# A change to a kernel

A Trainium2 kernel in raw Bass. Each change is traced through the code before it is run; then its result is given, and at the end why.

## The inputs

From the reference program:

~~~python
D_MODEL = 1024
BATCH = 1
SEQ = 256
DEPTH = 1
DEC_BATCH = 8
DEC_SEQ = 1
PAST_LEN = 1024
PAGE_SIZE = 128
HEAD_DIM = 64
A_HEADS = 8
A_WIDTH = A_HEADS * HEAD_DIM
A_DECAY_RANK = 64
A_ICLR_RANK = 64
A_GATE_RANK = 128
A_GN_EPS = 64e-5
B_HEADS = 8
B_KV_HEADS = 2
B_GROUP = B_HEADS // B_KV_HEADS
B_WIDTH = B_HEADS * HEAD_DIM
KV_WIDTH = B_KV_HEADS * HEAD_DIM
CMP_BLOCK = 32
CMP_HIDDEN = 128
SEL_BLOCK = 64
SEL_RATIO = SEL_BLOCK // CMP_BLOCK
TOP_N = 16
WINDOW = 512
Q_BLOCK = 128
FORCE_SCORE = 1e4
N_BUCKETS = 32
MAX_EXACT = N_BUCKETS // 2
MAX_DISTANCE = 1024
N_EXPERTS = 32
TOP_K = 4
D_FF = 1024
SWIGLU_ALPHA = 1.702
SWIGLU_LIMIT = 7.0
MOE_CHUNK = 128
NORM_EPS = 1e-6
NEG_INF = -1e30
A_COLS = (A_WIDTH, A_WIDTH, A_WIDTH, A_DECAY_RANK, A_ICLR_RANK, A_GATE_RANK)
A_PROJ = 3 * A_WIDTH + A_DECAY_RANK + A_ICLR_RANK + A_GATE_RANK
B_PROJ = B_WIDTH + 6 * KV_WIDTH + 3 * B_HEADS
GATE_PROJ = 2 * D_MODEL
MIX_COLS = (A_PROJ, B_PROJ, GATE_PROJ)
~~~

The reference program's inputs, by name, type and shape:

~~~text
x_prompt: float32 [1, 256, 1024]
x_sample: float32 [8, 1, 1024]
cache_cmp_kv: float32 [1, 80, 128, 2, 2, 64]
cache_sel_kv: float32 [1, 80, 128, 2, 2, 64]
state_win_kv: float32 [1, 8, 512, 2, 2, 64]
state_rwkv: float32 [1, 8, 8, 64, 64]
state_rwkv_shift: float32 [1, 8, 1792]
page_table: int32 [8, 8]
norm_attn: float32 [1, 1024]
w_in: float32 [1, 1024, 5144]
mu_shift: float32 [1, 1792]
w0: float32 [1, 512]
w_decay_up: float32 [1, 64, 512]
a0: float32 [1, 512]
w_iclr_up: float32 [1, 64, 512]
w_gate_up: float32 [1, 128, 512]
k_k: float32 [1, 512]
k_a: float32 [1, 512]
r_k: float32 [1, 8, 64]
ln_x_w: float32 [1, 512]
ln_x_b: float32 [1, 512]
pe_cmp_k: float32 [1, 32, 64]
pe_cmp_v: float32 [1, 32, 64]
w_cmp_k1: float32 [1, 2048, 128]
w_cmp_k2: float32 [1, 128, 64]
w_cmp_v1: float32 [1, 2048, 128]
w_cmp_v2: float32 [1, 128, 64]
rel_bias: float32 [32, 8]
w_br_a: float32 [1, 512, 1024]
w_br_b: float32 [1, 512, 1024]
w_out: float32 [1, 1024, 1024]
norm_ffn: float32 [1, 1024]
w_router: float32 [1, 1024, 32]
b_router: float32 [1, 32]
w_up: float32 [1, 32, 1024, 2048]
b_up: float32 [1, 32, 2048]
w_down: float32 [1, 32, 1024, 1024]
b_down: float32 [1, 32, 1024]
norm_final: float32 [1024]
~~~

## The kernel

This version passes the check below. Parts that the changes do not touch are left out, as marked.

~~~python
import math
from contextlib import ExitStack
import numpy as np
import concourse.bass as bass
from concourse import mybir
F32 = mybir.dt.float32
BF16 = mybir.dt.bfloat16
I32 = mybir.dt.int32
U32 = mybir.dt.uint32
ALU = mybir.AluOpType
ACT = mybir.ActivationFunctionType
AX = mybir.AxisListType.X
P = 128
D = 1024
KD = D // P
TP, TS = 256, 8
T = TP + TS
TILES = [(0, P), (P, P), (TP, TS)]
# ... lines 19 to 24 left out
NORM_EPS, GN_EPS = 1e-6, 64e-5
NPAGE, PAGE, NB = 8, 128, 8
PAST = NPAGE * PAGE
NEG = -1e30
SCALE = HD ** -0.5
NEXP, TOPK, FF = 32, 4, 1024
# ... lines 31 to 33 left out
SLOTS = 64
MORE = 16
# ... lines 36 to 42 left out
NPRM = _r
# ... lines 44 to 78 left out
def build(nc, a, o, scratch):
    ctx = ExitStack()
    with ctx:
        stage_sems = []
        def sem(name, lasting=False):
            s = nc.alloc_semaphore(name)
            if not lasting:
                stage_sems.append(s)
            return s
# ... lines 88 to 91 left out
        def sb(stack, name, shape, dt=F32, side=None):
            return stack.enter_context(nc.sbuf_tensor(name, shape, dt, side=side))
        def at(name, shape, place, dt=F32):
            return nc.alloc_sbuf_tensor_at(name, shape, dt, offset=place)
        class Signal:
            def __init__(self, name, lasting=False):
                self.sem, self.n = sem(name, lasting), 0
        def stepper(eng, chain):
            def step(ins, signal=None):
                s = signal or chain
                s.n += 1
                ins.then_inc(s.sem, 1)
                eng.wait_ge(s.sem, s.n)
            return step
        act_chain, dve_chain, pool_chain = (Signal(n + "_step", lasting=True) for n in ("act", "dve", "pool"))
        psum = ctx.enter_context(nc.psum_tensor("bank", [P, 8, 512], F32))
# ... lines 108 to 112 left out
        gain = sb(ctx, "ffn_gain", [P, D])
        R = {}
        after = P
# ... lines 116 to 140 left out
        def slot_of(k):
            return pairs[k // 2][:, k % 2, :]
# ... lines 143 to 176 left out
        def cmp_weights(sp, dst, late, done, paced=False):
# ... lines 178 to 218 left out
        def project(ps, ar, q, wc, av, br, vt, ktt, r, k, v):
            with nc.Block() as block, ExitStack() as st:
# ... lines 221 to 245 left out
                sq, ms, root, xn_ok = sem("squares"), sem("mean_squares"), sem("roots"), sem("xn_ready")
# ... lines 247 to 300 left out
                def _(act):
# ... lines 302 to 309 left out
                    def squares(i, t):
                        n = TILES[t][1]
                        sq_tmp = flat(br)[:, 0:D] if i % 2 == 0 else flat(br)[:, D:2 * D]
                        act.wait_ge(x_in[t], 16)
                        if i == 2:
                            act.wait_ge(sq, 1)
                        nc.scalar.activation(sq_tmp[0:n], x[0:n, t, :], ACT.Square, accum_out=ss[0:n, t:t + 1]).then_inc(sq, 1)
                    def rooted(i, t):
                        n = TILES[t][1]
                        act.wait_ge(ms, i + 1)
                        nc.scalar.activation(ss[0:n, t:t + 1], ss[0:n, t:t + 1], ACT.Sqrt).then_inc(root, 1)
# ... lines 321 to 376 left out
                def _(dve):
# ... lines 378 to 380 left out
                    def mean(i, t):
                        n = TILES[t][1]
                        dve.wait_ge(sq, i + 1)
                        ts_(ss[0:n, t:t + 1], ss[0:n, t:t + 1], 1.0 / D, NORM_EPS, ALU.mult, ALU.add).then_inc(ms, 1)
                    def scaled(i, t):
                        n = TILES[t][1]
                        dve.wait_ge(root, i + 1)
                        step(nc.vector.reciprocal(ss[0:n, t:t + 1], ss[0:n, t:t + 1]))
                        ts_(x[0:n, t, :], x[0:n, t, :], ss[0:n, t:t + 1], None, ALU.mult).then_inc(xn_ok, 1)
# ... lines 390 to 470 left out
                def _(pe):
# ... lines 472 to 533 left out
                    for i in range(6):
                        t0, n = TILES[i // 2]
# ... lines 536 to 566 left out
        def rwkv_chunks(ar, q, bk, wc, av, br, vt, ktt, r, v):
            with nc.Block() as block, ExitStack() as st:
                L, X, Y, AK, RK = (sb(st, "m_" + n, [P, 16, HD]) for n in ("L", "X", "Y", "AK", "RK"))
# ... lines 570 to 576 left out
                n, half = TS * 8, HD // 2
                sS, vec, val, s_in, wkv_out = (C[z] for z in ("sS", "vec", "val", "s_in", "wkv_out"))
                m_c, m_a, m_b = sem("at_bt_done"), sem("bt_rows_done"), sem("kt_rows_done")
                l_ok, y_ok, x_ok, rb_ok, ak_ok, rk_ok = (Signal("m_%s_ready" % z) for z in ("L", "Y", "X", "RB", "AK", "RK"))
# ... lines 581 to 584 left out
                nd, ne, sd, s_ok = sem("add_done"), sem("add_ready"), sem("step_done"), Signal("state_ready")
# ... lines 586 to 592 left out
                def _(sp):
                    heads = lambda t: t.rearrange("b (h d) -> (b h) d", h=8)
                    rows = lambda t, i: t.rearrange("b h i j -> (b h) (i j)")[:, half * HD * i:half * HD * (i + 1)]
# ... lines 596 to 646 left out
                def _(dve):
# ... lines 648 to 650 left out
                    pair = lambda b, j: psum[:, b:b + 2, :].rearrange("p a (m c f) -> p (a m) c f", m=4, c=2)[:, :, j, :]
# ... lines 652 to 706 left out
                def _(pe):
# ... lines 708 to 775 left out
                    def added(lo, lh, rh, start, ok):
# ... lines 777 to 801 left out
                    for c in range(1, 4):
# ... lines 803 to 807 left out
                        for m in range(4):
                            for gs in halves_of:
                                lo = HD * (4 * (c % 2) + m)
# ... lines 811 to 814 left out
                        for m in range(4):
                            for gs in halves_of:
                                lo = HD * (4 * (c % 2) + m)
# ... lines 818 to 829 left out
        def attend():
            with ExitStack() as st:
                sel = sb(st, "sel_rows", [P, NB, 2, 4, 256])
                rows = sb(st, "sel_row_ids", [P, 16], U32)
# ... lines 834 to 849 left out
        def compress(sel, rows, qg, yb, B0, B1, gtok, bin_):
            with nc.Block() as block, ExitStack() as st:
# ... lines 852 to 861 left out
                n_h, half = TS * 8, HD // 2
# ... lines 863 to 865 left out
                eps = sb(st, "gn_eps", [P, 1])
                sqr, aff, eps_ok = (sem("gn_" + z) for z in ("squares", "affine", "eps"))
# ... lines 868 to 896 left out
                    b = scratch["bias"].tensor
# ... lines 898 to 926 left out
                def _(act):
# ... lines 928 to 956 left out
                    for kv in range(2):
                        for g in range(2):
                            nc.scalar.activation(gl[:, kv, g, :], banks[4 + 2 * kv + g][:, 0:T], ACT.Gelu_apprx_tanh,
                                                 bias=peb[:, kv:kv + 1]).then_inc(gl_ok, 1)
# ... lines 961 to 1109 left out
        def attend_prompt(sel, rows, qg, yb, B0, B1, gtok, sc_, sel_in, bin_):
            with nc.Block() as block, ExitStack() as st:
# ... lines 1112 to 1136 left out
                    sp.dma_start(sc_["bias"], bass.AP(scratch["bias"].tensor, ZERO, [[0, 16], [NX, 8], [1, PAST + 1]])).then_inc(sc_["in"], 16)
                    sp.wait_ge(cin, 16)
                @block.gpsimd
                def _(pool):
# ... lines 1141 to 1150 left out
                    for s in range(NB):
                        pool.wait_ge(mtd, s + 1)
                        for c in range(2):
                            pool.indirect_dma_start(sel[:, s, c].rearrange("p r n -> p (r n)"), None, src,
                                                    bass.IndirectOffsetOnAxis(ap=rows[:, 2 * s + c:2 * s + c + 1], axis=0)).then_inc(sel_in[s], 16)
                @block.scalar
                def _(act):
                    def gate(t):
                        act.wait_ge(mtd, t + 1)
                        nc.scalar.activation(gT[:, t, :], gate_bank(t)[:, 0:T], ACT.Tanh, scale=0.5).then_inc(mte, 1)
# ... lines 1161 to 1165 left out
                    for i, (h, tt) in enumerate(units):
                        nk = P * (tt + 1)
                        act.wait_ge(se_, i + 1)
                        for br in range(2):
                            ins = nc.scalar.activation(s_sb[:, i % 2, br, 0:nk], s_sb[:, i % 2, br, 0:nk], ACT.Exp,
                                                       bias=mx[:, i, br:br + 1], accum_out=den[:, i, br:br + 1])
# ... lines 1172 to 1177 left out
                        nc.scalar.activation(pTs[:, i % 2, 0:2 * nk], banks[2 + i % 2][:, 0:2 * nk], ACT.Copy).then_inc(te, 1)
                    gate(tile_beside[15])
                @block.vector
                def _(dve):
# ... lines 1182 to 1207 left out
                    def scores(i):
                        h, tt = units[i]
                        nk = P * (tt + 1)
                        bias = (B0, B1)[tt][:, h, ::-1][:, None, :].to_broadcast([P, 2, nk])
# ... lines 1212 to 1242 left out
                def _(pe):
# ... lines 1244 to 1314 left out
                    for i in range(16):
                        lo, n = (0, KD) if i < 8 else (KD // 2 * (i % 2), KD // 2)
# ... lines 1317 to 1323 left out
        def attend_samples(sel, qg, yb, B1, sc_, sel_in, br_in):
            with nc.Block() as block, ExitStack() as st:
                Q, bias, const, c_in = (sc_[z] for z in ("Q", "bias", "const", "in"))
# ... lines 1327 to 1336 left out
                ss, sw, PTc = b1[:, 0:PAST + 1], b1[:, PAST + 1:PAST + 514], b1[:, PAST + 514:PAST + 514 + P]
# ... lines 1338 to 1351 left out
                sexp, ptd, pte_a, pte_d, pv, y_ok, yt, ybt, ybe = (
                    sem("s_" + n) for n in ("exp", "p_turned", "pT_act", "pT_dve", "pv", "y_ready", "y_turned", "yb_turned", "yb_ready"))
# ... lines 1354 to 1372 left out
                def _(act):
# ... lines 1374 to 1377 left out
                    for u in by_act:
# ... lines 1379 to 1382 left out
                        if u == 5:
                            act.wait_ge(cx, 1)
                            nc.scalar.activation(sc[:], sc[:], ACT.Exp, bias=mx[:, 0:1], accum_out=den[:, 0:1]).then_inc(cexp, 1)
                    act.wait_ge(sx, 1)
                    nc.scalar.activation(ss, ss, ACT.Exp, bias=mx[:, 1:2], accum_out=den[:, 1:2]).then_inc(sexp, 1)
                    act.wait_ge(sx, 2)
                    nc.scalar.activation(sw, sw, ACT.Exp, bias=mx[:, 2:3], accum_out=den[:, 2:3]).then_inc(sexp, 1)
# ... lines 1390 to 1396 left out
                def _(dve):
# ... lines 1398 to 1466 left out
                    nc.vector.reduce_sum(y[:], parts.rearrange("p a d -> p d a"), axis=AX).then_inc(y_ok, 1)
                @block.tensor
                def _(pe):
# ... lines 1470 to 1473 left out
                    mmul(banks[0][:, 2 * P:2 * P + 24], one_b, sc_["gtok"][0:TS, 2, :], start=True, stop=True).then_inc(own_d, 1)
# ... lines 1475 to 1555 left out
                    pe.wait_ge(y_ok, 1)
# ... lines 1557 to 1559 left out
        def merge(sel, br_in):
            with nc.Block() as block, ExitStack() as st:
# ... lines 1562 to 1606 left out
                def _(act):
                    nc.scalar.activation(root_w[:], ident[:, 0:1], ACT.Sqrt)
                    for m in range(KD):
                        act.wait_ge(od, m + 1)
                        nc.scalar.activation(xT[:, m, :], banks[m % 2][:, 0:T], ACT.Copy, scale=0.5).then_inc(oe, 1)
                    act.wait_ge(partd, 1)
                    nc.scalar.activation(part[:, 0, :], banks[2][:, 0:T], ACT.Copy).then_inc(part_a, 1)
# ... lines 1614 to 1674 left out
        B, S = {}, {}
# ... lines 1676 to 1693 left out
        def route(st):
# ... lines 1695 to 1698 left out
            ss, top_d = sb(st, "ffn_ss", [P, 3]), sb(st, "top_below", [P, 3, TOPK])
# ... lines 1700 to 1706 left out
            part, slot, ocol, first = (sb(st, "rt_" + n, [P, 3, TOPK]) for n in ("part", "slot", "ocol", "first"))
# ... lines 1708 to 1720 left out
            ms, root, h_ok, td, te, lgd, rkd = (sem("rt_" + n) for n in (
                "ms", "root", "h_ready", "turned", "x_ready", "logits", "ranks"))
            more_ok, more_tab, more_rows = (sem("rt_more_" + n) for n in ("cells", "table", "rows"))
            own_ok, first_d, first_ok = (sem("rt_first_" + n) for n in ("pick", "summed", "rows"))
# ... lines 1725 to 1729 left out
            def act_routes(act):
                act.wait_ge(ms, 2)
                nc.scalar.activation(ss[:], ss[:], ACT.Sqrt).then_inc(root, 1)
                nc.scalar.activation(warm[:], ident[:, 0:1], ACT.Exp)
                def rows_out(i):
                    t, n, cols = i // 2, TILES[i // 2][1], slice(512 * (i % 2), 512 * (i % 2) + 512)
                    act.wait_ge(td, i + 1)
                    nc.scalar.activation(x[0:n, t, cols], row_banks[i][0:n, :], ACT.Copy).then_inc(te, 1)
                    if i == 0:
                        act.wait_ge(rst_ok, 1)
                    nc.scalar.activation(h[0:n, t, cols], row_banks[i][0:n, :], ACT.Copy, scale=ss[0:n, t:t + 1]).then_inc(h_ok, 1)
                    if i % 2:
                        t0 = TILES[t][0]
                        act.wait_ge(h_ok, i + 1)
                        act.dma_start(scratch["h"][t0:t0 + n, :], h[0:n, t, :]).then_inc(S["rows_stored"], 16)
# ... lines 1745 to 1751 left out
                nc.scalar.activation(B["x0"], banks[4], ACT.Copy).then_inc(first_ok, 1)
            def dve_routes(dve):
# ... lines 1754 to 1761 left out
                ts_(ss[:, 0:2], means(0, 2, P), NORM_EPS, None, ALU.add).then_inc(ms, 1)
                ts_(ss[0:TS, 2:3], means(2, 3, TS), NORM_EPS, None, ALU.add).then_inc(ms, 1)
                dve.wait_ge(root, 1)
                nc.vector.reciprocal(ss[:], ss[:]).then_inc(rst_ok, 1)
# ... lines 1766 to 1800 left out
                dve.wait_ge(S["x_turned"], 1)
# ... lines 1802 to 1856 left out
            def pool_routes_more(pool):
                pool.wait_ge(more_rows, 1)
            def pe_routes_more(pe):
# ... lines 1860 to 1866 left out
            def pe_routes(pe):
# ... lines 1868 to 1874 left out
                for i in range(6):
                    t0, n = TILES[i // 2]
# ... lines 1877 to 1907 left out
                mm.then_inc(S["x_turned"], 1)
# ... lines 1909 to 1917 left out
        def expert_tiles(B, S, st, sp_routes, pool_routes, act_routes, dve_routes, pe_routes, gains, dve_routes_more, pool_routes_more, pe_routes_more):
            early_banks = ((2, 7), (2, 4), (0, 2), (0, 3), (1, 5), (1, 6))
            late_banks = ((2, 4), (2, 2), (0, 3), (0, 5), (1, 0), (1, 1))
            LATE = 16
            linear_ok = sem("ex_linear_ready")
            root_in = sb(st, "root_table", [P, 1])
            names = ("w", "x_in", "x_turned", "xT", "up", "g", "lin", "sig", "l", "h", "h_turned", "hT", "down", "y_ready", "comb", "idx", "pick", "tw", "back", "added")
            w_in, x_in, x_turned, xT_ready, up_done, g_ready, lin_ready, sig_ready, l_ok, h_ready, h_turned, hT_ready, \
# ... lines 1926 to 1935 stand in the diff
                with eng.If((more_of(eng) if count is None else count) > 0):
                    if routes_more is not None:
                        routes_more(eng)
                    tile(0, eng.value_load(over[0:1, MORE:MORE + 1], min_val=0, max_val=NEXP - 1), True)
                    with eng.Fori(1, MORE) as c:
                        tile(c, eng.value_load(over[0:1, bass.ds(c + MORE, 1)], min_val=0, max_val=NEXP - 1), False)
            with nc.Block() as block:
                @block.sync
                def _(sp):
                    sp_routes(sp)
                    def up(e, wait, parts=range(4), first_free=False):
                        for q in parts:
                            if first_free and q == 0:
                                sp.wait_ge(S["up_used"], 1)
                            elif wait and q < 3:
                                sp.wait_ge(S["up_used"], 3 * (e - 1) + q + 1)
                            elif wait:
                                sp.wait_ge(S["up_done"], e)
                            sp.dma_start(pairs[q][:],
                                         a["w_up"][0][bass.ds(e, 1), 256 * q:256 * q + 256, :].rearrange("e (p c) n -> (e p) c n", c=2)
                                         ).then_inc(ring_in[2 * q], 16)
                    def down(e, half, wait):
                        for j in range(2):
                            slot = 8 + 4 * half + 2 * j
                            if wait and j < 1:
                                sp.wait_ge(S["down_used"], 1 * (e - 2) + j + 1)
                            elif wait:
                                sp.wait_ge(S["down_done"], e - 1)
                            sp.dma_start(pairs[slot // 2][:],
                                         a["w_down"][0][bass.ds(e, 1), 512 * j:512 * j + 512, :].rearrange("e (p b c) n -> (e p) b (c n)", b=2, c=2)
                                         ).then_inc(ring_in[slot], 16)
                    up(1, True, (1, 2, 3))
                    up(2, True, first_free=True)
# ... lines 1969 to 1989 stand in the diff
                    sp.wait_ge(win_copied, 16)
                    sp.wait_ge(outs.sem, outs.n)
                @block.gpsimd
                def _(pool):
                    step = stepper(pool, pool_chain)
                    last_row = pool.to_reg(2 * T - 1)
                    def gather(e, n, wait):
                        if wait:
                            pool.wait_ge(S["x_in"], 16 * (e - 1))
                        nc.gpsimd.tensor_copy(B["si"][:], src_row[:, bass.ds(e, 1)]).then_inc(S["idx"], 1)
                        pool.wait_ge(S["idx"], n)
                        if wait:
                            pool.wait_ge(S["x_turned"], e)
                        pool.nop(nofuse=True)
                        pool.indirect_dma_start(B["xg"][:], None, halves(scratch["h"]), bass.IndirectOffsetOnAxis(ap=B["si"][:, 0:1], axis=0),
                                                bounds_check=last_row, oob_is_err=False).then_inc(S["x_in"], 16)
                    pool_routes(pool)
# ... lines 2007 to 2025 stand in the diff
                    def turned_h(e):
                        act.wait_ge(S["h_turned"], e + 1)
                        nc.scalar.activation(B["hT"][:].rearrange("p a b -> p (a b)"), banks[7][:], ACT.Copy).then_inc(S["hT_ready"], 1)
                    def sigmoid(e):
                        act.wait_ge(S["g_ready"], e + 1)
                        nc.scalar.activation(B["sig"][:], B["g"][:], ACT.Sigmoid, scale=1.702).then_inc(S["sig_ready"], 1)
                    def rows(e, wait):
                        act.wait_ge(S["down_done"], e + 1)
                        if wait:
                            act.wait_ge(S["comb"], 3 * e)
                        nc.scalar.activation(B["y"][:], banks[4][:], ACT.Copy).then_inc(S["y_ready"], 1)
                    sigmoid(0)
                    turned_h(0)
                    sigmoid(1)
                    rows(0, False)
                    with act.Fori(2, LATE) as e:
                        turned_h(e - 1)
                        sigmoid(e)
# ... lines 2044 to 2056 stand in the diff
                        nc.scalar.activation(B["sig"][:], B["g"][:], ACT.Sigmoid, scale=1.702).then_inc(sig_ready, 1)
                        act.wait_ge(h_turned, c + 1)
                        copy(B["hT"][:].rearrange("p a b -> p (a b)"), banks[7]).then_inc(hT_ready, 1)
# ... lines 2060 to 2079 stand in the diff
                    dve_routes(dve)
                    def gained_x(e):
                        dve.wait_ge(S["x_turned"], e + 1)
                        gains(banks[6])
                    def back(e):
                        nc.vector.tensor_copy(B["tw"][:], slot_tw[:, bass.ds(e, 1), :].rearrange("p c j -> p (c j)")).then_inc(S["tw_read"], 1)
                        dve.wait_ge(S["tw_read"], e + 1)
                        nc.vector.tensor_scalar(B["back"][:], B["iota"][:], B["tw"][:, 0:1], B["tw"][:, 1:2], ALU.is_equal, ALU.mult).then_inc(S["back_ready"], 1)
                    def adds(e, wait, to):
                        if wait:
                            dve.wait_ge(S["added"], 6 * e)
                        for i, (t, bank) in enumerate(to):
                            n = TILES[t][1]
                            dve.wait_ge(S["comb"], 3 * e + i // 2 + 1)
                            dst = x[0:n, t, 512 * (i % 2):512 * (i % 2) + 512]
                            nc.vector.tensor_tensor(dst, banks[bank][0:n, :], dst, ALU.add).then_inc(S["added"], 1)
                    def pick_upper(e):
                        nc.vector.tensor_copy(B["pick_up"][:], B["pick"][:, bass.ds(e, 1)].to_broadcast([2 * NEXP, SLOTS])).then_inc(S["pick_up"], 1)
# ... lines 2098 to 2104 stand in the diff
                        dve.wait_ge(S["g_ready"], e + 1)
                        dve.wait_ge(S["u_read"], e + 1)
                        nc.vector.scalar_tensor_tensor(lin[:], lin[:], 1.0, g[:], ALU.add, ALU.mult).then_inc(linear_ok, 1)
# ... lines 2108 to 2114 stand in the diff
                    gained_x(1)
                    tile(1)
                    gained_x(2)
                    pick_lower(1)
                    adds(0, False, early_banks)
                    back(1)
# ... lines 2121 to 2147 stand in the diff
                        nc.vector.tensor_copy(B["pick_up"][:], B["pick"][:, bass.ds(e, 1)].to_broadcast([2 * NEXP, SLOTS])).then_inc(pick_ok, 1)
                        dve.wait_ge(x_turned, c + 1)
                        for k in range(2):
                            ks = slice(SLOTS * k, SLOTS * k + SLOTS)
# ... lines 2152 to 2165 left out
                        nc.vector.tensor_scalar(B["back"][:], B["iota"][:], B["tw"][:, 0:1], B["tw"][:, 1:2], ALU.is_equal, ALU.mult).then_inc(back_ok, 1)
                        dve.wait_ge(comb_ok, c + 1)
                        for i, (t, bank) in enumerate(sums):
                            n = TILES[t][1]
                            dst = x[0:n, t, 512 * (i % 2):512 * (i % 2) + 512]
# ... lines 2171 to 2197 stand in the diff
                    def turn_x(e, back=False):
                        pe.wait_ge(S["x_in"], 16 * e)
                        if back:
                            pe.wait_ge(S["added"], 6 * (e - 2))
                        for k in range(4):
                            mm = nc.tensor.transpose(banks[6][:, P * k:P * k + P], B["xg"][:, 256 * (k // 2):256 * (k // 2) + 256].rearrange("s (p c) -> s c p", c=2)[:, k % 2, :], ident)
                        mm.then_inc(S["x_turned"], 1)
                    def turn_h(e):
                        pe.wait_ge(S["h_ready"], e + 1)
                        for k in range(4):
                            mm = nc.tensor.transpose(banks[7][:, P * k:P * k + P], B["h"][:].rearrange("s (p c) -> s c p", c=4)[:, k, :], ident)
                        mm.then_inc(S["h_turned"], 1)
                    def comb(e, wait, to, read=None):
                        pe.wait_ge(S["y_ready"], e + 1)
                        pe.wait_ge(S["back_ready"], e + 1)
                        if wait:
                            pe.wait_ge(S["added"], 6 * e)
                        for i, (t, bank) in enumerate(to):
                            if bank == 0:
                                pe.wait_ge(S["u_read"], read)
                            hs = slice(SLOTS * (i % 2), SLOTS * (i % 2) + SLOTS)
                            mm = mmul(banks[bank], B["back"][hs, P * t:P * t + P], B["y"][hs, :], start=True, stop=True)
                            if i % 2:
                                mm.then_inc(S["comb"], 1)
                    def up(e, wait, back, late=False, first_pair=None, e_ninth=False):
                        if late:
                            pe.wait_ge(S["added"], 6 * (e - 1))
# ... lines 2225 to 2227 left out
                        for n in (0, 2, 1, 3):
                            lo, es = SLOTS * (n % 2), slice(NEXP * (n // 2), NEXP * (n // 2) + NEXP)
                            mmul(banks[n // 2][lo:lo + SLOTS, :], B["pick_up"][es, :], B["bias"][es, 512 * n:512 * n + 512], start=True, stop=False)
                        pe.wait_ge(S["xT_ready"], e + 1)
                        for k in range(KD):
                            if back and k == 2:
                                comb(e - 2, back > 1, early_banks)
                            if back and k == 4:
                                pe.wait_ge(S["added"], 6 * (e - 2) + 1)
                            if wait and not late and k == 4:
                                turn_h(e - 1)
                            if first_pair is not None and k == 0:
# ... lines 2240 to 2244 left out
                            for n in range(4):
                                lo = SLOTS * (n % 2)
                                mm = mmul(banks[n // 2][lo:lo + SLOTS, :], B["xT"][:, k % 4, SLOTS * (k // 4):SLOTS * (k // 4) + SLOTS],
                                          (ninth[:, k, :] if e_ninth and k < 2 else slot_of(k))[:, 512 * n:512 * n + 512], start=False, stop=(k == KD - 1))
                            if k % 2 and k < KD - 1:
# ... lines 2250 to 2256 stand in the diff
                            pe.wait_ge(S["added"], 6 * (e - 1) + 1)
                        pe.wait_ge(S["pick_down"], e + 1)
# ... lines 2259 to 2264 stand in the diff
                                k = 4 * j + c
                                for n in range(2):
                                    mm = mmul(banks[4][SLOTS * n:SLOTS * n + SLOTS, :], B["hT"][:, k % 4, SLOTS * (k // 4):SLOTS * (k // 4) + SLOTS],
                                              slot_of(8 + 4 * half + 2 * j + c // 2)[:, D * (c % 2) + 512 * n:D * (c % 2) + 512 * n + 512], start=False, stop=(k == KD - 1))
                            if j < 1:
                                mm.then_inc(S["down_used"], 1)
                        mm.then_inc(S["down_done"], 1)
                    pe_routes(pe)
                    up(0, False, 0, False, ring_in[0])
                    turn_x(1)
                    up(1, True, 0, False, S["ninth_in"], True)
                    turn_x(2)
                    down(0, 0, 0, False)
                    up(2, True, 1)
                    turn_x(3, True)
                    down(1, 0, 1, True)
# ... lines 2281 to 2312 stand in the diff
                        mm.then_inc(x_turned, 1)
                        pe.wait_ge(xT_ready, c + 1)
                        pe.wait_ge(pick_ok, c + 1)
                        pe.wait_ge(w_in, 256 * (c + 1))
                        for n in range(4):
                            lo = SLOTS * (n % 2)
                            for k in range(KD):
                                mmul(banks[n // 2][lo:lo + SLOTS, :], B["xT"][:, k % 4, SLOTS * (k // 4):SLOTS * (k // 4) + SLOTS],
                                     slot_of(k)[:, 512 * n:512 * n + 512], start=(k == 0), stop=False)
                            mm = mmul(banks[n // 2][lo:lo + SLOTS, :], B["pick_up"][0:NEXP, :], B["bias"][0:NEXP, 512 * n:512 * n + 512], start=False, stop=True)
# ... lines 2323 to 2327 left out
                        pe.wait_ge(hT_ready, c + 1)
                        for n in range(2):
                            lo = SLOTS * n
                            for k in range(KD):
                                mmul(banks[4][lo:lo + SLOTS, :], B["hT"][:, k % 4, SLOTS * (k // 4):SLOTS * (k // 4) + SLOTS],
                                     slot_of(8 + k // 2)[:, D * (k % 2) + 512 * n:D * (k % 2) + 512 * n + 512], start=(k == 0), stop=False)
                            mm = mmul(banks[4][lo:lo + SLOTS, :], B["pick_up"][0:NEXP, :], B["bias"][0:NEXP, 2 * FF + 512 * n:2 * FF + 512 * n + 512], start=False, stop=True)
                        mm.then_inc(down_done, 1)
                        pe.wait_ge(y_ready, c + 1)
                        pe.wait_ge(back_ok, c + 1)
                        for i, (t, bank) in enumerate(sums):
# ... lines 2339 to 2346 stand in the diff
        clear_semaphores()
        expert_buffers()
        experts()
        bridge.close()
CONST_NAMES = ("c_masks", "c_carry", "c_hot", "c_cmp_seen", "c_cols", "c_samples", "c_numbers", "c_rank", "c_dest", "c_pick")
SCRATCH = [("rwkv_in", (6, TS, 512), F32), ("rwkv_out", (TS, 512), F32),
           ("bias", (8, NX), F32), ("h", (T, D), F32)]
# ... lines 2354 to 2377 left out
~~~

## The check

Each version is built for the chip and then run in the instruction-level simulator with its race detector on. The run must end, and the outputs must be finite and agree with the reference within bounds. A version can fail by a data race, a semaphore race, a deadlock, NaN or inf, wrong values, a read of memory that it has not written, or a refusal by the build. The simulator fills memory that was never written with NaN and refuses most reads of bytes that still belong to an earlier tile. The race detector takes semaphore waits and drains, with what follows from them, as order. Queue order serves between TensorE's matmuls and transposes, except in the row-tile case below; on another engine it does not order a compute instruction's write after an earlier compute instruction's read, whatever the distance. It also counts as data races, when nothing orders them, two engines on one PSUM bank and 32-partition quadrant, reads included; two matmuls from different row tiles of one tiling mode into one bank and quadrant; and two Pool instructions in which different Q7 cores both read or both write the same 16 partitions, the cores being counted from each operand's start partition. A wait on an engine's compute instruction covers its earlier compute instructions. Most reads of SBUF or PSUM bytes last written under another tensor's name are refused, padding included.

## Change 1, to the kernel above

~~~diff
--- before.py
+++ after.py
@@ -1926,10 +1926,10 @@
                 down_done, y_ready, comb_ok, idx, pick_ok, tw_read, back_ok, added = (sem("more_" + n) for n in names)
             y = B["y"]
             sums = ((0, 2), (0, 3), (1, 5), (1, 6), (2, 7), (2, 0))
-            sq_out, z = ([slot_of(3 * i + t)[:, 0:D] for t in range(3)] for i in range(2))
-            ss = sb(st, "final_ss", [P, 3])
-            sq, ms, root, y_ok = (sem("fin_" + n) for n in ("squares", "ms", "root", "y_ready"))
-            x_ok = Signal("fin_x_ready")
+            sq_out, z = [slot_of(t)[:, 0:D] for t in range(3)], slot_of(3)[0:TS, 0:D]
+            ss, eps = sb(st, "final_ss", [P, 3]), sb(st, "final_eps", [P, 1])
+            sq, root, z_ok, s_ok, eps_ok = (sem("fin_" + n) for n in ("squares", "roots", "sample_gained", "sample_scale", "eps"))
+            y_ok = [sem(f"fin_y_ready{t}") for t in range(3)]
             def more_of(eng):
                 return eng.value_load(over[0:1, 0:1], min_val=0, max_val=MORE)
             def each(eng, tile, count=None, routes_more=None):
@@ -1969,21 +1969,25 @@
                     down(2, 0, True)
                     up(3, True)
                     down(3, 1, True)
-                    with sp.Fori(2, NEXP // 2) as pair:
-                        for half in range(2):
-                            up(2 * pair + half, True)
-                            down(2 * pair + half, half, True)
+                    def pairs_of_experts(lo, hi):
+                        with sp.Fori(lo, hi) as pair:
+                            for half in range(2):
+                                up(2 * pair + half, True)
+                                down(2 * pair + half, half, True)
                     def further(c, e, first):
-                        if not first:
-                            sp.wait_ge(down_done, c)
                         for k in range(8):
                             sp.dma_start(slot_of(k), a["w_up"][0][bass.ds(e, 1), P * k:P * k + P, :].rearrange("e p n -> (e p) n")).then_inc(w_in, 16)
                             sp.dma_start(slot_of(8 + k // 2)[:, D * (k % 2):D * (k % 2) + D],
                                          a["w_down"][0][bass.ds(e, 1), P * k:P * k + P, :].rearrange("e p n -> (e p) n")).then_inc(w_in, 16)
-                    sp.wait_ge(S["down_done"], NEXP)
-                    each(sp, further)
-                    for t, (t0, n) in enumerate(TILES):
-                        sp.wait_ge(y_ok, t + 1)
+                        sp.wait_ge(down_done, c + 1)
+                    def ring_empty(sp):
+                        sp.wait_ge(S["down_done"], LATE)
+                    pairs_of_experts(2, LATE // 2)
+                    each(sp, further, None, ring_empty)
+                    pairs_of_experts(LATE // 2, NEXP // 2)
+                    for t in (0, 2, 1):
+                        t0, n = TILES[t]
+                        sp.wait_ge(y_ok[t], 1)
                         dst = o["y_p"][0, t0:t0 + n, :] if t < 2 else o["y_s"][:, 0, :]
                         sp.dma_start(dst, x[0:n, t, :]).then_inc(outs.sem, 16)
                         outs.n += 16
@@ -2007,19 +2011,23 @@
                     step(nc.gpsimd.memset(B["xg"][:], 0.0))
                     pool.wait_ge(S["table_read"], 1)
                     gather(1, 1, False)
-                    with pool.Fori(1, NEXP - 1) as e:
+                    with pool.Fori(1, LATE - 1) as e:
                         gather(e + 1, e + 1, True)
                     def further(c, e, first):
                         nc.gpsimd.tensor_copy(B["si"][:], src_row[:, bass.ds(c + NEXP, 1)]).then_inc(idx, 1)
                         pool.wait_ge(idx, c + 1)
-                        if not first:
-                            pool.wait_ge(x_turned, c)
                         pool.nop(nofuse=True)
                         pool.indirect_dma_start(B["xg"][:], None, halves(scratch["h"]), bass.IndirectOffsetOnAxis(ap=B["si"][:, 0:1], axis=0),
                                                 bounds_check=last_row, oob_is_err=False).then_inc(x_in, 16)
                         pool.wait_ge(x_in, 16 * (c + 1))
-                    pool.wait_ge(S["x_turned"], NEXP)
+                        pool.wait_ge(x_turned, c + 1)
+                    pool.wait_ge(S["x_turned"], LATE)
                     each(pool, further, None, pool_routes_more)
+                    with pool.Fori(LATE - 1, NEXP - 1) as e:
+                        gather(e + 1, e + 1, True)
+                    (_, n2) = TILES[2]
+                    pool.wait_ge(S["added"], 6 * (NEXP - 1) + 2)
+                    nc.gpsimd.tensor_tensor(z, x[0:n2, 2, :], gain[0:n2, :], ALU.mult).then_inc(z_ok, 1)
                 @block.scalar
                 def _(act):
                     act_routes(act)
@@ -2044,13 +2052,6 @@
                         rows(e - 1, True)
                     turned_h(LATE - 1)
                     rows(LATE - 1, True)
-                    with act.Fori(LATE, NEXP - 1) as e:
-                        sigmoid(e)
-                        turned_h(e)
-                        rows(e, True)
-                    sigmoid(NEXP - 1)
-                    turned_h(NEXP - 1)
-                    rows(NEXP - 1, True)
                     copy = lambda dst, bank: nc.scalar.activation(dst, bank[:], ACT.Copy)
                     def further(c, e, first):
                         act.wait_ge(g_ready, c + 1)
@@ -2060,20 +2061,24 @@
                         act.wait_ge(down_done, c + 1)
                         copy(y[:], banks[4]).then_inc(y_ready, 1)
                     each(act, further)
+                    with act.Fori(LATE, NEXP - 1) as e:
+                        sigmoid(e)
+                        turned_h(e)
+                        rows(e, True)
+                    sigmoid(NEXP - 1)
+                    turned_h(NEXP - 1)
                     nc.scalar.activation(root_in[:], ident[:, 0:1], ACT.Sqrt)
-                    act.wait_ge(x_ok.sem, 1)
-                    def squares(t, n):
+                    rows(NEXP - 1, True)
+                    act.wait_ge(eps_ok, 2)
+                    for i, t in enumerate((2, 0, 1)):
+                        n = TILES[t][1]
+                        act.wait_ge(S["added"], 6 * (NEXP - 1) + 2 * i + 2)
                         nc.scalar.activation(sq_out[t][0:n], x[0:n, t, :], ACT.Square, accum_out=ss[0:n, t:t + 1]).then_inc(sq, 1)
-                    def rooted(t, n):
-                        act.wait_ge(ms, t + 1)
-                        nc.scalar.activation(ss[0:n, t:t + 1], ss[0:n, t:t + 1], ACT.Sqrt).then_inc(root, 1)
-                    (_, n0), (_, n1), (_, n2) = TILES
-                    squares(0, n0)
-                    squares(1, n1)
-                    rooted(0, n0)
-                    squares(2, n2)
-                    rooted(1, n1)
-                    rooted(2, n2)
+                        act.wait_ge(sq, i + 1)
+                        nc.scalar.activation(ss[0:n, t:t + 1], ss[0:n, t:t + 1], ACT.Sqrt, bias=eps[0:n, 0:1], scale=1.0 / D).then_inc(root, 1)
+                    act.wait_ge(z_ok, 1)
+                    act.wait_ge(s_ok, 1)
+                    nc.scalar.activation(x[0:TS, 2, :], z, ACT.Copy, scale=ss[0:TS, 2:3]).then_inc(y_ok[2], 1)
                 @block.vector
                 def _(dve):
                     g, lin, h = B["g"], B["lin"], B["h"]
@@ -2098,7 +2103,7 @@
                     def pick_lower(e):
                         dve.wait_ge(S["down_done"], e)
                         nc.vector.tensor_copy(B["pick_down"][:], B["pick"][:, bass.ds(e, 1)].to_broadcast([2 * NEXP, SLOTS])).then_inc(S["pick_down"], 1)
-                    def tile(e):
+                    def tile(e, picked=True):
                         dve.wait_ge(S["up_done"], e + 1)
                         nc.vector.tensor_scalar(g[:], banks[0][:], 7.0, None, ALU.min).then_inc(S["g_ready"], 1)
                         nc.vector.tensor_scalar(lin[:], banks[1][:], 7.0, -7.0, ALU.min, ALU.max).then_inc(S["u_read"], 1)
@@ -2108,7 +2113,8 @@
                         dve.wait_ge(linear_ok, e + 1)
                         dve.wait_ge(S["sig_ready"], e + 1)
                         nc.vector.tensor_tensor(h[:], lin[:], B["sig"][:], ALU.mult).then_inc(S["h_ready"], 1)
-                        pick_upper(e + 1)
+                        if picked:
+                            pick_upper(e + 1)
                     back(0)
                     dve.wait_ge(S["rows_stored"], 48)
                     tile(0)
@@ -2121,27 +2127,21 @@
                     tile(2)
                     gained_x(3)
                     pick_lower(2)
-                    with dve.Fori(3, LATE) as e:
+                    with dve.Fori(3, LATE - 1) as e:
                         adds(e - 2, True, early_banks)
                         back(e - 1)
                         tile(e)
                         gained_x(e + 1)
                         pick_lower(e)
+                    adds(LATE - 3, True, early_banks)
+                    back(LATE - 2)
+                    tile(LATE - 1, False)
+                    pick_lower(LATE - 1)
                     adds(LATE - 2, True, late_banks)
                     back(LATE - 1)
-                    with dve.Fori(LATE, NEXP - 1) as e:
-                        pick_lower(e)
-                        tile(e)
-                        gained_x(e + 1)
-                        adds(e - 1, True, late_banks)
-                        back(e)
-                    pick_lower(NEXP - 1)
-                    tile(NEXP - 1)
-                    adds(NEXP - 2, True, late_banks)
-                    back(NEXP - 1)
                     more_tiles = more_of(dve)
-                    adds(NEXP - 1, True, late_banks)
-                    dve.wait_ge(S["added"], 6 * NEXP)
+                    adds(LATE - 1, True, late_banks)
+                    dve.wait_ge(S["added"], 6 * LATE)
                     def further(c, e, first):
                         if not first:
                             dve.wait_ge(down_done, c)
@@ -2171,27 +2171,35 @@
                             nc.vector.tensor_tensor(dst, banks[bank][0:n, :], dst, ALU.add).then_inc(added, 1)
                         dve.wait_ge(added, 6 * (c + 1))
                     each(dve, further, more_tiles, dve_routes_more)
+                    pick_upper(LATE)
+                    gained_x(LATE)
+                    pick_lower(LATE)
+                    tile(LATE)
+                    gained_x(LATE + 1)
+                    back(LATE)
+                    with dve.Fori(LATE + 1, NEXP - 1) as e:
+                        pick_lower(e)
+                        tile(e)
+                        gained_x(e + 1)
+                        adds(e - 1, True, late_banks)
+                        back(e)
+                    nc.vector.memset(ss[:], 0.0).then_inc(eps_ok, 1)
+                    nc.vector.memset(eps[:], NORM_EPS).then_inc(eps_ok, 1)
+                    pick_lower(NEXP - 1)
+                    tile(NEXP - 1, False)
+                    adds(NEXP - 2, True, late_banks)
+                    back(NEXP - 1)
+                    adds(NEXP - 1, True, late_banks)
                     step = stepper(dve, dve_chain)
-                    step(nc.vector.memset(ss[:], 0.0), x_ok)
-                    def gained(t, n):
-                        step(nc.vector.tensor_tensor(z[t][0:n], x[0:n, t, :], gain[0:n, :], ALU.mult))
-                    def mean(t, n):
-                        dve.wait_ge(sq, t + 1)
-                        nc.vector.tensor_scalar(ss[0:n, t:t + 1], ss[0:n, t:t + 1], 1.0 / D, NORM_EPS, ALU.mult, ALU.add).then_inc(ms, 1)
-                    def scaled(t, n):
-                        dve.wait_ge(root, t + 1)
-                        step(nc.vector.reciprocal(ss[0:n, t:t + 1], ss[0:n, t:t + 1]))
-                        nc.vector.tensor_scalar(x[0:n, t, :], z[t][0:n], ss[0:n, t:t + 1], None, ALU.mult).then_inc(y_ok, 1)
-                    (_, n0), (_, n1), (_, n2) = TILES
-                    gained(0, n0)
-                    mean(0, n0)
-                    gained(1, n1)
-                    mean(1, n1)
-                    scaled(0, n0)
-                    gained(2, n2)
-                    mean(2, n2)
-                    scaled(1, n1)
-                    scaled(2, n2)
+                    for i, t in enumerate((2, 0, 1)):
+                        n = TILES[t][1]
+                        dve.wait_ge(root, i + 1)
+                        if t == 2:
+                            nc.vector.reciprocal(ss[0:n, t:t + 1], ss[0:n, t:t + 1]).then_inc(s_ok, 1)
+                        else:
+                            step(nc.vector.reciprocal(ss[0:n, t:t + 1], ss[0:n, t:t + 1]))
+                            dve.wait_ge(S["added"], 6 * NEXP)
+                            nc.vector.scalar_tensor_tensor(x[0:n, t, :], x[0:n, t, :], ss[0:n, t:t + 1], gain[0:n, :], ALU.mult, ALU.mult).then_inc(y_ok[t], 1)
                 @block.tensor
                 def _(pe):
                     mmul = nc.tensor.matmul
@@ -2250,7 +2258,6 @@
                                 mm.then_inc(S["up_used"], 1)
                         mm.then_inc(S["up_done"], 1)
                     def down(e, pair, half, wait, late=False):
-                        pe.wait_ge(S["hT_ready"], e + 1)
                         if wait:
                             pe.wait_ge(S["y_ready"], e)
                         if late:
@@ -2259,6 +2266,7 @@
                         for n in range(2):
                             mmul(banks[4][SLOTS * n:SLOTS * n + SLOTS, :], B["pick_down"][0:NEXP, :], B["bias"][0:NEXP, 2 * FF + 512 * n:2 * FF + 512 * n + 512],
                                  start=True, stop=False)
+                        pe.wait_ge(S["hT_ready"], e + 1)
                         for j in range(2):
                             pe.wait_ge(ring_in[8 + 4 * half + 2 * j], 16 * (pair + 1))
                             for c in range(4):
@@ -2281,32 +2289,23 @@
                     up(3, True, 2)
                     turn_x(4, True)
                     down(2, 1, 0, True)
-                    with pe.Fori(2, LATE // 2) as pair:
+                    with pe.Fori(2, LATE // 2 - 1) as pair:
                         up(2 * pair, True, 2)
                         turn_x(2 * pair + 1, True)
                         down(2 * pair - 1, pair - 1, 1, True)
                         up(2 * pair + 1, True, 2)
                         turn_x(2 * pair + 2, True)
                         down(2 * pair, pair, 0, True)
+                    up(LATE - 2, True, 2)
+                    turn_x(LATE - 1, True)
+                    down(LATE - 3, LATE // 2 - 2, 1, True)
+                    up(LATE - 1, True, 2)
+                    down(LATE - 2, LATE // 2 - 1, 0, True)
                     comb(LATE - 2, True, late_banks, LATE)
                     turn_h(LATE - 1)
                     down(LATE - 1, LATE // 2 - 1, 1, True, True)
-                    def expert(e, pair, half, more):
-                        up(e, True, 0, True)
-                        comb(e - 1, True, late_banks, e + 1)
-                        if more:
-                            turn_x(e + 1)
-                        turn_h(e)
-                        down(e, pair, half, True, True)
-                    with pe.Fori(LATE // 2, NEXP // 2 - 1) as pair:
-                        for half in range(2):
-                            expert(2 * pair + half, pair, half, True)
-                    expert(NEXP - 2, NEXP // 2 - 1, 0, True)
-                    expert(NEXP - 1, NEXP // 2 - 1, 1, False)
-                    comb(NEXP - 1, True, late_banks, NEXP)
+                    comb(LATE - 1, True, late_banks, LATE)
                     def further(c, e, first):
-                        if not first:
-                            pe.wait_ge(added, 6 * c)
                         pe.wait_ge(x_in, 16 * (c + 1))
                         for k in range(4):
                             mm = nc.tensor.transpose(banks[6][:, P * k:P * k + P], B["xg"][:, P * k:P * k + P], ident)
@@ -2339,8 +2338,26 @@
                             hs = slice(SLOTS * (i % 2), SLOTS * (i % 2) + SLOTS)
                             mm = mmul(banks[bank], B["back"][hs, P * t:P * t + P], y[hs, :], start=True, stop=True)
                         mm.then_inc(comb_ok, 1)
-                    pe.wait_ge(S["added"], 6 * NEXP)
+                        pe.wait_ge(added, 6 * (c + 1))
+                    pe.wait_ge(S["added"], 6 * LATE)
                     each(pe, further, None, pe_routes_more)
+                    def expert(e, pair, half, more, behind=True):
+                        up(e, True, 0, True)
+                        if behind:
+                            comb(e - 1, True, late_banks, e + 1)
+                        if more:
+                            turn_x(e + 1)
+                        turn_h(e)
+                        down(e, pair, half, True, True)
+                    turn_x(LATE)
+                    expert(LATE, LATE // 2, 0, True, False)
+                    expert(LATE + 1, LATE // 2, 1, True)
+                    with pe.Fori(LATE // 2 + 1, NEXP // 2 - 1) as pair:
+                        for half in range(2):
+                            expert(2 * pair + half, pair, half, True)
+                    expert(NEXP - 2, NEXP // 2 - 1, 0, True)
+                    expert(NEXP - 1, NEXP // 2 - 1, 1, False)
+                    comb(NEXP - 1, True, late_banks, NEXP)
         rwkv()
         clear_semaphores()
         attend()
~~~

### Trace

1. Hunks in order.
- Final buffers: `sq_out` becomes slots 0 to 2, `z` slot 3 rows 0:8, new `eps`, semaphores `z_ok`, `s_ok`, `eps_ok`, and three `y_ok`.
- SP: the ring loads split at pair 8, with `further` between them after `down_done` >= 16; output order becomes 0, 2, 1.
- Pool: gathers 2 to 15, then `further`, then gathers 16 to 31, then a multiply into `z`.
- ACT: the late loop moves behind `each`; the final squares and roots are rewritten with bias `eps`.
- DVE `tile`: gains `picked`.
- DVE order: loop 3..14, a peeled 15, `further`, experts 16..31, new tail.
- PE `down`: the `hT_ready` wait moves below the two bias matmuls.
- PE order: pair loop 2..6, peeled experts 14 and 15, `comb(15)`, `further`, late experts.

2. SP ring. Does the split keep counts? Pairs 2..7 load experts 4..15, and pairs 8..15 load 16..31. `up(16)` waits `up_used` >= 3*15+q+1, that is 46, 47, 48, and expert 15 supplies 46..48. If `further` runs, it overwrites slots 0 to 11 only after `sp.wait_ge(S["down_done"], LATE)`, and it ends with `sp.wait_ge(down_done, c + 1)`, so refilling follows the last reads. PE's `ring_in` targets of 16*(pair+1) are untouched by `w_in`. Closed.

3. Pool. Gather 1 plus loop e=1..14 gives gathers 1..15, so `S["x_in"]` reaches 240. `S["x_turned"]` counts expert 0 in the routes plus `turn_x` 1..15, which is 16, so the wait for `LATE` is met. The later loop starts at e=15: `gather(16, 16, True)` waits `x_in` >= 240, `idx` >= 16 and `x_turned` >= 16. At e=30 it waits `x_turned` >= 31. In `further`, the closing wait for `x_turned` c+1 protects `xg`, and the wait for `x_in` protects `si`. No gap.

4. DVE counts. Loop e=3..14 does `adds(1..12)`, `back(2..13)`, `tile(3..14)`, `gained_x(4..15)`, `pick_lower(3..14)`. After it come `adds(13, early)`, `back(14)`, `tile(15, False)`, `pick_lower(15)`, `adds(14, late)`, `back(15)`, `adds(15, late)`: `added` totals 96. `pick_upper(16)` follows `each`, so the branch's overwriting of `pick_up` does not spoil it. `gained_x(16)` waits `x_turned` 17, which PE gives by `turn_x(LATE)` after `each`. The late loop e=17..30 adds 16..29, then 30 and 31. Counts agree.

5. PE counts. The pair loop 2..6 runs up 4..13, `turn_x` 5..14, down 3..12. Peeled: up 14, `turn_x(15)`, `down(13, 6, 1)`, up 15, `down(14, 7, 0)`, `comb(14)`, `turn_h(15)`, `down(15, 7, 1)`, `comb(15)`. All indices are right. One block is gone here, though: the old loop had `turn_x(16, True)` between `up(15)` and `down(14)`, and with it went the wait `pe.wait_ge(S["added"], 6 * (e - 2))`, that is `added` >= 84.

6. What did that wait protect? `up(15, True, 2)` calls `comb(13, True, early_banks)` at k=2. The second entry of `early_banks` is `(2, 4)`: product rows 0:128 are written to bank 4. DVE's `adds(13, True, early_banks)` reads `banks[4][0:8, :]` as its second add, raising `added` from 79 to 80. `down(14)` then starts with `mmul(banks[4][SLOTS * n:...], ..., start=True)`, writing the same bank and partitions 0 to 63. Does some wait of PE between these cover `added` 80?

7. The waits of PE after `comb(13)`, one by one.
- k=4 in `up(15)`: `added` >= 6*13+1 = 79. This covers only the bank 7 add.
- `turn_h(14)`: `h_ready` >= 15, from `tile(14)`, which stands before `adds(13)` in the DVE stream.
- `down(14)`: `y_ready` >= 14 from ACT `rows(13)`, whose own waits are `down_done` 14 and `comb` 39; neither follows the add.
- `late` is false, so `6 * (e - 1) + 1` is not waited for.
- `pick_down` >= 15: `pick_lower(14)` is the last line of loop trip e=14, before `adds(13)`.
- `hT_ready` >= 15, now below the bias matmuls: ACT `turned_h(14)` waits `h_turned` 15 from PE. It would not order the add even in its old place.
- Ring waits: SP loads wait on `up_used`, `up_done`, `down_used`, `down_done`, all PE's own.
None comes from a DVE instruction at or after the second add of `adds(13)`. The next DVE work PE waits for is `back(14)` and `added` >= 84 in `comb(14)`, which comes after `down(14)`.

8. Is the same order missing in steady trips? At pair=2: `up(5)` does `comb(3)`, then `turn_x(6, True)` waits `added` >= 24, which includes `adds(3)` fully, then `down(4)`. The peeled `up(14)`, `turn_x(15, True)` waits 78, covering `adds(12)` before `down(13)`. Only `down(14)` lacks it. The matmuls for k=4..7 give time but no ordering. The PSUM page of the Trainium skill says a TensorE write and a VectorE read on one bank and quadrant at once is a collision, not arbitrated, so this is an unordered write after read on bank 4, quadrant 0.

9. Other places. In the late section `down` has `late=True` and waits 6*(e-1)+1, the bank 4 add being first in `late_banks`. For `down(16)`, 91 is already met. `comb(15)` waits `added` 90, `y_ready` 16, and `u_read` 16 for banks 0 and 1. `up(16)` with late waits 90, and all banks are free since PE waited 96 before `each`. These hold.

10. Tail. Pool's multiply reads `x` and `gain` in SBUF and waits `added` 188, the two tile 2 adds. Slot 3's last read by `up(31)` precedes that through `comb(31)`. ACT waits `eps_ok` 2 before reading `eps` and before its accumulator writes `ss`; its tile 2 result waits `z_ok` and `s_ok`, so `x` is overwritten after Pool's read. DVE writes tiles 0 and 1 after `root`, which follows the squares' reads. `y_ok` is separate per tile, so its order 0, 2, 1 meets no ambiguity. No fault there.

11. Weighing: the counts all meet, so no deadlock is expected. The one finding is PE `down(14)` bias matmul into bank 4 against the DVE add from bank 4 in `adds(13)`, with no wait between them once `turn_x(16, True)` is gone. It lies on the unconditional path, and a detector that accepts only waits and drains, with what follows from them, should report it. A data race is forecast.

Verdict before the run: it fails with a data race (chance of passing: 5 in 100).

### Result

The version failed with a data race.

~~~text
PsumBankConflict: PSUM bank conflict (core 0): PE WRITE(bank) and the earlier DVE READ(bank) both use PSUM bank 4, partitions 0-31, and nothing orders them: the earlier instruction is DVE instruction #756 and engine PE is only synchronized with DVE instructions through #755.
Prior Instruction I-5913 : DVE TensorTensor wait:S[ex_comb]>=40 out=[dt.float32@x_set+2560:[[3072, 8], [1, 512]]] in=[dt.float32@bank_set+2048:[[4096, 8], [1, 512]], dt.float32@x_set+2560:[[3072, 8], [1, 512]]] op=AluOpType.add  update:S[ex_added]++1
Current Instruction I-6995 :  PE Matmult wait:S[ex_pick_down]>=15 out=[dt.float32@bank_set+2048:[[4096, 64], [1, 512]]] in=[dt.float32@ex_bias_58_set+2048:[[3072, 32], [1, 512]], dt.float32@ex_pick_down_4902_set:[[64, 32], [1, 64]]] start_tensor_calc=True stop_tensor_calc=False tile_size=(32, 64) tile_position=(0, 0) 
~~~

## Trying a fix

Steps 5 to 8 already found this fault: the message's DVE read of bank 4, partitions 0-31, is the `(2, 4)` add of `adds(13)`, gated by `ex_comb` 40, and its PE write is the bias matmul of `down(14)`, gated by `ex_pick_down` 15. The repair must restore the order formerly given by `added` 84.

~~~diff
--- before.py
+++ after.py
@@ -2301,4 +2301,5 @@
                     down(LATE - 3, LATE // 2 - 2, 1, True)
                     up(LATE - 1, True, 2)
+                    pe.wait_ge(S["added"], 6 * (LATE - 2))
                     down(LATE - 2, LATE // 2 - 1, 0, True)
                     comb(LATE - 2, True, late_banks, LATE)
~~~

The wait for 84 covers all six adds of `adds(13)`, so bank 4 is read before `down(14)` overwrites it. Those adds need only `comb(13)`, issued inside `up(15)`, so no cycle arises, and `comb(14)` asks for the same count afterwards. The counts across the branch and in the tail agree. What remains is a second race that the early stop hid, in the moved expert work or the new tail. Chance of passing: 88 in 100.

The patched version passed the check.

The run confirms that the added wait cures the race on bank 4; no further fault was reported, and it was not run on a chip. The count of 84 gives up overlap of `down(14)` with the last four adds of `adds(13)`; 80 at the same line would cover bank 4. "Those adds need only `comb(13)`" is false: `adds(13)` also waits for `added` 78, and `pick_lower(14)` before it waits for `down_done` 14. PE supplies that in `down(13)`, so no cycle arises.

## Why change 1 failed

The deciding rule, in the Trainium skill's PSUM page and in the check, is that two engines may not be on one bank and quadrant unordered. That page says the hardware does not arbitrate, so results on a chip can be wrong when the two overlap (not run). Before the change, `turn_x(2 * pair + 2, True)` at pair 7 protected these lines with its wait of 84.

The trace in hindsight. The forecast was right. Steps 5 to 7 decided it, and they hold. Step 7's claim that no PE wait covers the add passed over left-out lines in `up`. The message settles that doubt with its limit on PE's knowledge of DVE. The stopped run left steps 9 and 10, on the late section and the tail, open; the patched version's pass shows no race there under this check.

To carry over. When a loop's last trip is peeled and a call is dropped from it, list the waits inside that call. For each PSUM bank and quadrant used next, check that some remaining wait, or what follows from it, reaches the last use of it by another engine, reads and writes alike. For SBUF, check this wherever the same bytes are used and one of the two uses is a write.
